# Gated linear recurrence, windowed attention and two MLPs over 544 tokens

A Trainium2 kernel in raw Bass, and a series of changes to it. Each change is traced through the code, then its result is given.

The kernel runs 512 prompt and 32 sample tokens, in column halves of 256 and 288, through a gated linear recurrence, an MLP, windowed attention and a second MLP, with a scaled residual and a layer norm after each. Weights stream through a ring of four stages; for each job the Scalar engine writes a rounded `hi` and the Vector engine subtracts it to get `lo`, counted by `s_whi` and `s_wlo`. Matrix products fill eight PSUM banks as numbered units, and `s_unit`, `s_evA` and `s_evV` count the units written and read. `vecs` holds biases, norm weights, masks and sinks; `acc` holds the residual stream, which Pool scales by `ALPHA`. Nothing is scheduled automatically: the queue order of each engine and explicit semaphore counts order everything.

## The inputs

The reference program's inputs, by name, type and shape:

~~~text
x_prompt: float32 [1, 512, 1024]
x_sample: float32 [8, 4, 1024]
state_lru_h: float32 [1, 8, 1024]
state_lru_conv: float32 [1, 8, 3, 1024]
cache_swa_k: float32 [1, 8, 128, 2, 64]
cache_swa_v: float32 [1, 8, 128, 2, 64]
lru_w_x: float32 [1, 1024, 1024]
lru_b_x: float32 [1, 1024]
lru_w_y: float32 [1, 1024, 1024]
lru_b_y: float32 [1, 1024]
lru_conv_w: float32 [1, 4, 1024]
lru_conv_b: float32 [1, 1024]
lru_w_ga: float32 [1, 8, 128, 128]
lru_b_ga: float32 [1, 8, 128]
lru_w_gi: float32 [1, 8, 128, 128]
lru_b_gi: float32 [1, 8, 128]
lru_lam: float32 [1, 1024]
lru_w_out: float32 [1, 1024, 1024]
lru_b_out: float32 [1, 1024]
swa_w_qkv: float32 [1, 1024, 1280]
swa_b_qkv: float32 [1, 1280]
swa_sinks: float32 [1, 16]
swa_w_o: float32 [1, 1024, 1024]
swa_b_o: float32 [1, 1024]
mlp_w_up: float32 [2, 1024, 4096]
mlp_w_down: float32 [2, 4096, 1024]
ln1_g: float32 [2, 1024]
ln1_b: float32 [2, 1024]
ln2_g: float32 [2, 1024]
ln2_b: float32 [2, 1024]
~~~

## The kernel

This version passes the check below. Parts that the changes do not touch are left out, as marked.

~~~python
import numpy as np
import concourse.bass as bass
from concourse import mybir
from contextlib import ExitStack
F32 = mybir.dt.float32
F32R = mybir.dt.float32r
ALU = mybir.AluOpType
ACT = mybir.ActivationFunctionType
AX = mybir.AxisListType
D = 1024
SEQ, DEC_B, DEC_T = 512, 8, 4
NS = DEC_B * DEC_T
TOK = SEQ + NS
KT = D // 128
DFF = 4 * D
CHUNKS = DFF // 512
WIN = 128
NB = SEQ // WIN
NKV, GRP, HD = 2, 8, 64
CONV = 4
ALPHA = float(4.0 ** 0.25)
EPS = 1e-5
GELU_IN = 1.0 / 0.044715
GELU_OUT = 0.044715 * float(np.sqrt(2.0 / np.pi))
NEG = -1.0e30
HALF = [(0, 256), (256, TOK - 256)]
HW = TOK - 256
VEC = {}
# ... lines 29 to 35 left out
NVEC = _at
def step_width(T):
    return WIN + NS if T == 16 else (WIN if T < 4 else 2 * WIN)
def tile_pos(L, h, m):
    return 16 * L + 8 * h + m
BESIDE = [(2,), (3, 4), (5, 6), (7,)]
STAGES = 4
SLOTS = 8
BANKS = 8
def build(nc, xp_t, xs_t, vec, w_y, w_x, w_ga, w_gi, w_out, w_qkv, w_o, w_up, w_down,
          ck_t, cache_k, cache_v, y_t, small, k_p, v_p, k_s, v_s):
    ctx = ExitStack()
    with ctx:
# ... lines 49 to 114 left out
        bank = ctx.enter_context(nc.psum_tensor("bank", [128, BANKS, 512], F32))
        def sem(name):
            return ctx.enter_context(nc.semaphore(name))
# ... lines 118 to 151 left out
        def V(name, a=0, n=1):
            at = VEC[name][0]
            return vecs[:, at + a:at + a + n]
# ... lines 155 to 176 left out
        def unit_of(name, L, h, m):
            return mark[(name, L, h, 0 if m < 2 else 2)] + (m if m < 2 else m - 2)
# ... lines 179 to 188 left out
        def read_by(n, who):
            return sum(1 for r in reader[:n] if r == who)
# ... lines 191 to 231 left out
        def next_jobs(s):
            p, h = s // 2, s % 2
            j = (job_at[("pair", p + 1)] if p < 3 else job_at[("o", 0, 0)])[0]
            return range(j, j + 2) if h == 0 else range(j + 2, j + (5 if p < 3 else 4))
        def next_slabs(name):
            return range(job_at[name][0], job_at[name][0] + 4)
# ... lines 238 to 243 left out
        def mixed(T, dst):
            src = bank[:, pv_bank(T), 0:256]
            if T < 16:
                n, i = T // 4, 2 * (T % 4)
                return (dst[:, i:i + 2, WIN * n:WIN * n + WIN],
                        src.rearrange("p (i q) -> p i q", i=2))
            return (dst[:, :, SEQ:TOK].rearrange("p i (b t) -> p b i t", t=DEC_T),
                    src.rearrange("p (b i t) -> p b i t", b=DEC_B, i=KT))
        @block.sync
        def _(sp):
            def load(j, src, i=None, per=0):
                if i is None:
                    if j >= STAGES:
                        sp.wait_ge(s_wlo, j - STAGES + 1)
                else:
                    sp.wait_ge(s_wlo, i * per + (j - STAGES + 1))
                n = int(np.prod(src.shape[1:]))
                dst = stage[:, j % STAGES, 0:n]
# ... lines 262 to 292 left out
            for p in range(4):
# ... lines 294 to 300 left out
                j = job_at[("gates", p)][0]
                sp.wait_ge(s_wlo, j - STAGES + 1)
                dst = stage[:, j % STAGES, 0:512].rearrange("p (b g c) -> p b g c", b=2, g=2)
                for n, w in enumerate((w_ga, w_gi)):
# ... lines 305 to 323 left out
        for j, (kind, _) in enumerate(jobs):
            count[j % STAGES] += 32 if kind == "g" else 16
            arrivals.append(count[j % STAGES])
        def split_targets(j):
            kind, w = jobs[j]
            if kind == "g":
                p = (j - 4) // 5
                return gate_hi[:, p % 2, :], gate_lo[:, p % 2, :], stage[:, j % STAGES, 0:512]
            return w_hi[:, w % SLOTS, :], w_lo[:, w % SLOTS, :], stage[:, j % STAGES, :]
        @block.scalar
        def _(act):
            A = nc.scalar.activation
            seq = [0]
            def ordered(ins):
                seq[0] += 1
                ins.then_inc(s_seqA, 1)
                return seq[0]
            def split(js, i=None, per=0, per_units=0, freed=0):
                for j in js:
                    hi, _, raw = split_targets(j)
                    kind, w = jobs[j]
                    if i is None:
                        act.wait_ge(s_arrived[j % STAGES], arrivals[j])
                        if kind == "w" and w >= SLOTS:
                            act.wait_ge(s_unit, free_at[w - SLOTS])
                        if kind == "g" and j >= 14:
                            act.wait_ge(s_unit, mark[("gate", 2 * ((j - 4) // 5) - 3)] + 4)
                    else:
                        act.wait_ge(s_arrived[j % STAGES], i * (16 * per // STAGES) + arrivals[j])
                        act.wait_ge(s_unit, i * per_units + freed)
                    A(hi, raw, ACT.Copy).then_inc(s_whi, 1)
            def unit(n):
                act.wait_ge(s_unit, n + 1)
                return bank[:, n % BANKS, :]
            def x_split(h, ks=range(4)):
                c0, n = HALF[h]
                for k in ks:
                    if h == 0:
                        act.wait_ge(s_xa[k], 16)
                    elif k == 0:
                        act.wait_ge(s_xb, 32)
                    A(x_hi[:, 2 * k:2 * k + 2, c0:c0 + n], acc[:, 2 * k:2 * k + 2, c0:c0 + n], ACT.Copy)\
                        .then_inc(s_xhi, 1)
            x_split(0, [0])
            late = VEC["sinks"][0]
            act.dma_start(vecs[:, 0:late], vec[:, 0:late]).then_inc(s_vec, 16)
            split([0])
            x_split(0, [1, 2])
            split([1])
            x_split(0, [3])
            split([2, 3])
            act.wait_ge(s_vec, 16)
            act.dma_start(vecs[:, late:NVEC], vec[:, late:NVEC]).then_inc(s_vec, 16)
            def chain(s):
                p, (_, n) = s // 2, HALF[s % 2]
                m0 = mark[("gate", s)]
                if s >= 1:
                    act.wait_ge(s_p, s)
                for t in range(2):
                    m = 2 * p + t
                    A(th_r[:, t, :n], unit(m0 + 2 * t)[:, :n], ACT.Tanh, bias=dv[:, 0, m:m + 1], scale=0.5)\
                        .then_inc(s_evA, 1)
                    A(th_g[:, t, :n], unit(m0 + 2 * t + 1)[:, :n], ACT.Tanh, bias=dv[:, 1, m:m + 1], scale=0.5)\
                        .then_inc(s_evA, 1)
                act.wait_ge(s_evA, read_by(m0 + 4, "A"))
                for t in range(2):
                    m = 2 * p + t
                    last = ordered(A(decay[:, t, :n], th_r[:, t, :n], ACT.Exp, bias=dv[:, 2, m:m + 1],
                                     scale=dv[:, 2, m:m + 1]))
                act.wait_ge(s_seqA, last)
                for t in range(2):
                    m = 2 * p + t
                    last = ordered(A(th_r[:, t, :n], th_r[:, t, :n], ACT.Tanh, bias=dv[:, 3, m:m + 1],
                                     scale=dv[:, 3, m:m + 1]))
                return last
# ... lines 399 to 414 left out
            def gelu_in(s, t):
# ... lines 416 to 418 left out
                if t:
                    act.wait_ge(s_evA, read_by(mark[("y", s)] + 2, "A"))
                    if s >= 1:
                        act.wait_ge(s_gy, s)
                    A(sq[:, :, :n], z[:, s % 2, :, :n], ACT.Square).then_inc(s_gsq, 1)
            def gelu_tanh(s):
                _, n = HALF[s % 2]
                act.wait_ge(s_gin, s + 1)
                A(sq[:, :, :n], sq[:, :, :n], ACT.Tanh, scale=GELU_OUT).then_inc(s_gth, 1)
            for s in range(8):
                _, n = HALF[s % 2]
                act.wait_ge(s_halo, s + 1)
                copy_u(s, 0)
                if s:
                    split(next_jobs(s)[:1])
                copy_u(s, 1)
                if s == 0:
                    x_split(1)
                    split([4])
                    split(next_jobs(s)[:1])
                    act.wait_ge(s_sp, 1)
                    A(tiny[:, 2, :], tiny[:, 1, :], ACT.Exp, scale=-1.0).then_inc(s_spe, 1)
                if s == 1:
                    act.wait_ge(s_dv, 1)
                if s >= 1:
                    gelu_tanh(s - 1)
                if s >= 2:
                    chain_hi(s - 2)
                if s >= 1:
                    last = chain(s - 1)
                act.wait_ge(s_conv, s + 1)
                if s >= 1:
                    act.wait_ge(s_unit, mark[("gate", s - 1)] + 4)
                A(xc_hi[:, :, :n], xc[s % 2][:, :, :n], ACT.Copy).then_inc(s_xchi, 1)
                if s >= 2:
                    act.wait_ge(s_plo, s - 1)
                gelu_in(s, 0)
                if s >= 1:
                    chain_root(s - 1, last)
                gelu_in(s, 1)
                split(next_jobs(s)[1:])
            chain_hi(6)
            split(range(job_at[("o", 0, 1)][0], job_at[("o", 0, 1)][0] + 4))
            gelu_tanh(7)
            chain_root(7, chain(7))
            chain_hi(7)
            def square(L, h, m):
                c0, n = HALF[h]
                pos = tile_pos(L, h, m)
                act.wait_ge(s_s1, pos + 1)
                if pos >= 2:
                    act.wait_ge(s_s2, pos - 1)
                A(sqt[:, pos % 2, :n], acc[:, m, c0:c0 + n], ACT.Square).then_inc(s_sqt, 1)
            def norm_stats(L, h):
                _, n = HALF[h]
                m0 = mark[("ln", L, h)]
                idx = 2 * L + h
                if idx:
                    act.wait_ge(s_xhat, 4 * idx)
                A(mean[:, :n], unit(m0)[:, :n], ACT.Copy).then_inc(s_evA, 1)
                act.wait_ge(s_var, idx + 1)
                A(rstd[:, :n], msq[:, :n], ACT.Sqrt).then_inc(s_std, 1)
            def norm_apply(L, h, beside=lambda t: None):
                c0, n = HALF[h]
                idx = 2 * L + h
                for k in range(KT):
# ... lines 485 to 487 left out
                    if L < 3:
                        A(x_hi[:, k, c0:c0 + n], xhat, ACT.Identity, bias=b, scale=g).then_inc(s_yhi, 1)
                        if 8 * idx + k >= 2:
                            act.wait_ge(s_ylo, 8 * idx + k - 1)
                        A(y_tmp[:, k % 2, :n], xhat, ACT.Identity, bias=b, scale=g).then_inc(s_y, 1)
                    elif k % 2 == 0:
                        A(xhat, xhat, ACT.Identity, bias=b, scale=g).then_inc(s_yout[0], 1)
                    if k % 2:
                        beside(k // 2)
            def tiles(L, early, late):
                def beside(t):
                    for m in BESIDE[t]:
                        square(L, 1, m)
                    split(late[t:t + 1])
                for m in range(KT):
                    split(early[m:m + 1])
                    square(L, 0, m)
                square(L, 1, 0)
                square(L, 1, 1)
                norm_stats(L, 0)
                norm_apply(L, 0, beside)
            def up(l, q, c=0, i=0):
# ... lines 510 to 514 left out
                A(relu[:, q % 2, :n], bank[:, n0 % BANKS, :n], ACT.Relu).then_inc(s_evA, 1)
                act.wait_ge(s_evA, i * 8 + read_by(n0 + 1, "A"))
                A(m_hi[:, q % 4, c0:c0 + n], relu[:, q % 2, :n], ACT.Square).then_inc(s_hhi, 1)
            def mlp(l):
                j0 = job_at[("mlp", l)][0]
                split(range(j0 + 4, j0 + 6))
                norm_stats(2 * l, 1)
                def beside(t):
                    up(l, t)
                    split(range(j0 + 6 + t, min(j0 + 7 + t, j0 + 8)))
                norm_apply(2 * l, 1, beside)
                for q in range(4, 8):
                    up(l, q)
                with act.Fori(0, CHUNKS - 1) as i:
                    split(range(j0 + 8, j0 + 12), i, 8, 24, mark[("loop", l)])
                    for q in range(8):
                        if q % 2 == 0:
                            split([j0 + 12 + q // 2], i, 8, 24, mark[("loop", l)] + 16)
                        up(l, q, 1, i)
                tiles(2 * l + 1, next_slabs(("qkv", 0)) if l == 0 else (), ())
# ... lines 535 to 570 left out
            def exponentials(T):
                w = step_width(T)
                act.wait_ge(s_max, T + 1)
                for e in range(4):
                    pr = probs[:, T % 3, e, 0:w]
                    ordered(A(pr, pr, ACT.Exp, bias=stat[:, T % 2, 1, e:e + 1], accum_out=stat[:, T % 2, 2, e:e + 1]))
                A(stat[:, T % 2, 4, :], stat[:, T % 2, 3, :], ACT.Exp).then_inc(s_exp, 1)
            exponentials(0)
            qkv(2, 0, range(2))
            qkv(2, 1, range(2))
            for it in range(17 + 2):
                if it + 1 < 17:
                    exponentials(it + 1)
                if it < 17:
                    act.wait_ge(s_pt, it + 1)
                    if it >= 2:
                        act.wait_ge(s_pv, it - 1)
                    ins = A(probs_t[:, it % 2, 0, :], bank[:, trans_bank(0), :], ACT.Copy)
                    if step_width(it) > WIN:
# ... lines 590 to 593 left out
                if it >= 2:
                    act.wait_ge(s_pv, it - 1)
                    dst, src = mixed(it - 2, x_hi)
                    A(dst, src, ACT.Copy).then_inc(s_ohi, 1)
# ... lines 598 to 604 left out
        def _(dve):
            vt = nc.vector
            seq = [0]
            def ordered(ins):
                seq[0] += 1
                ins.then_inc(s_seqV, 1)
                dve.wait_ge(s_seqV, seq[0])
            def split(js, i=None, per=0):
                for j in js:
                    hi, lo, raw = split_targets(j)
                    dve.wait_ge(s_whi, j + 1 if i is None else i * per + (j + 1))
                    vt.tensor_tensor(lo, raw, hi.bitcast(F32), ALU.subtract).then_inc(s_wlo, 1)
            def unit(n):
                dve.wait_ge(s_unit, n + 1)
                return bank[:, n % BANKS, :]
            def x_split(h, ks=range(4)):
                c0, n = HALF[h]
                for k in ks:
                    dve.wait_ge(s_xhi, 4 * h + k + 1)
                    vt.tensor_tensor(x_lo[:, 2 * k:2 * k + 2, c0:c0 + n], acc[:, 2 * k:2 * k + 2, c0:c0 + n],
                                     x_hi[:, 2 * k:2 * k + 2, c0:c0 + n].bitcast(F32), ALU.subtract).then_inc(s_xlo, 1)
            vt.memset(ones[:, :], 1.0 / D).then_inc(s_const, 1)
            vt.memset(zeros[:, :], 0.0).then_inc(s_const, 1)
            vt.memset(tiny[:, 6, :], 0.0).then_inc(s_hsq, 2)
            vt.memset(tiny[:, 7, :], 0.0).then_inc(s_hlo, 2)
            x_split(0, [0])
            split([0])
            x_split(0, [1, 2])
            split([1])
            x_split(0, [3])
            split([2, 3])
            def derive():
                lam = V("lam", 0, KT)
                ordered(vt.tensor_scalar(tiny[:, 0, :], lam, -1.0, None, ALU.mult))
                vt.tensor_tensor(tiny[:, 1, :], tiny[:, 0, :], lam, ALU.max).then_inc(s_sp, 1)
                vt.tensor_scalar(dv[:, 0, :], V("b_ga", 0, KT), 0.5, None, ALU.mult)
                vt.tensor_scalar(dv[:, 1, :], V("b_gi", 0, KT), 0.5, None, ALU.mult)
                vt.tensor_scalar(dv[:, 4, :], V("b_qkv", 2, KT), HD ** -0.5, None, ALU.mult)
                for L in range(3):
                    vt.tensor_scalar(dv[:, 5 + L, :], V("ln_g", L * KT, KT), ALPHA, None, ALU.mult)
                    if L == 1:
                        vt.scalar_tensor_tensor(dv[:, 8 + L, :], V("ln_b", L * KT, KT), ALPHA, V("b_o", 0, KT),
                                                ALU.mult, ALU.add)
                    else:
                        vt.tensor_scalar(dv[:, 8 + L, :], V("ln_b", L * KT, KT), ALPHA, None, ALU.mult)
                dve.wait_ge(s_spe, 1)
                e, zz, z2, f = (tiny[:, k, :] for k in (2, 3, 4, 5))
                ordered(vt.tensor_scalar(zz, e, 2.0, None, ALU.add))
                ordered(vt.reciprocal(z2, zz))
                ordered(vt.tensor_tensor(zz, e, z2, ALU.mult))
                ordered(vt.tensor_tensor(z2, zz, zz, ALU.mult))
                ordered(vt.tensor_scalar(f, z2, 1.0 / 15.0, None, ALU.mult))
                for k in (13, 11, 9, 7, 5, 3):
                    ordered(vt.scalar_tensor_tensor(f, f, 1.0 / k, z2, ALU.add, ALU.mult))
                ordered(vt.scalar_tensor_tensor(f, f, 1.0, zz, ALU.add, ALU.mult))
                ordered(vt.tensor_scalar(f, f, 2.0, None, ALU.mult))
                ordered(vt.tensor_scalar(tiny[:, 0, :], tiny[:, 0, :], 0.0, None, ALU.max))
                ordered(vt.tensor_tensor(f, f, tiny[:, 0, :], ALU.add))
                ordered(vt.tensor_scalar(dv[:, 3, :], f, 2.0, None, ALU.mult))
                vt.tensor_scalar(dv[:, 2, :], f, -4.0, None, ALU.mult).then_inc(s_dv, 1)
            def halo(s):
                p, h = s // 2, s % 2
                if s:
                    dve.wait_ge(s_conv, s)
                if h == 0:
                    vt.memset(u[:, :, 0:3], 0.0).then_inc(s_halo, 1)
                else:
                    at = VEC["conv_state"][0] + 2 * p * DEC_B * 3
                    state = vecs[:, at:at + 2 * DEC_B * 3].rearrange("p (t b k) -> p t b k", t=2, b=DEC_B)
                    for t in range(2):
                        seq[0] += 1
                        vt.tensor_copy(us[:, t, :, 0:3], state[:, t]).then_inc(s_seqV, 1)
                    vt.tensor_copy(u[:, :, 0:3], u[:, :, 256:259]).then_inc(s_halo, 1)
            def gated(s):
                _, n = HALF[s % 2]
                dve.wait_ge(s_evA, read_by(mark[("gate", s)] + 4, "A"))
                vt.scalar_tensor_tensor(th_g[:, :, :n], th_g[:, :, :n], 1.0, xc[s % 2][:, :, :n], ALU.add, ALU.mult)\
                    .then_inc(s_gated, 1)
            def recur(s):
                p, h = s // 2, s % 2
                c0, n = HALF[h]
                dve.wait_ge(s_root, s + 1)
                dve.wait_ge(s_gated, s + 1)
                ordered(vt.scalar_tensor_tensor(th_r[:, :, :n], decay[:, :, :n], 1.0, th_r[:, :, :n],
                                                ALU.add, ALU.mult))
                ordered(vt.scalar_tensor_tensor(th_g[:, :, :n], th_r[:, :, :n], 0.5, th_g[:, :, :n],
                                                ALU.mult, ALU.mult))
                if h == 1:
                    first = slice(256, n, DEC_T)
                    h0 = V("h0", 2 * p * DEC_B, 2 * DEC_B).rearrange("p (t b) -> p t b", t=2)
                    t3 = tiny[:, 6:8, :]
                    ordered(vt.tensor_tensor(t3, decay[:, :, first], h0, ALU.mult))
                    ordered(vt.tensor_tensor(th_g[:, :, first], th_g[:, :, first], t3, ALU.add))
                    ordered(vt.memset(decay[:, :, first], 0.0))
                for t in range(2):
                    m = 2 * p + t
                    init = 0.0 if h == 0 else out_small[:, m, 0:1]
                    ins = vt.tensor_tensor_scan(th_r[:, t, :n], decay[:, t, :n], th_g[:, t, :n], init,
                                                ALU.mult, ALU.add)
                    ins.then_inc(s_scan, 1)
                dve.wait_ge(s_scan, 2 * s + 2)
                for t in range(2):
                    m = 2 * p + t
                    seq[0] += 1
                    vt.tensor_copy(out_small[:, m, 0:1], th_r[:, t, 255:256]).then_inc(s_seqV, 1)
                    if h == 1:
                        seq[0] += 1
                        vt.tensor_copy(out_small[:, m, 1:9], th_r[:, t, 256 + DEC_T - 1:n:DEC_T]).then_inc(s_seqV, 1)
                dve.wait_ge(s_gy, s + 1)
                vt.scalar_tensor_tensor(z[:, s % 2, :, :n], th_r[:, :, :n], 0.5, z[:, s % 2, :, :n],
                                        ALU.mult, ALU.mult).then_inc(s_p, 1)
            def gelu_out(s):
                _, n = HALF[s % 2]
                dve.wait_ge(s_gth, s + 1)
                vt.scalar_tensor_tensor(z[:, s % 2, :, :n], sq[:, :, :n], 1.0, z[:, s % 2, :, :n], ALU.add, ALU.mult)\
                    .then_inc(s_gy, 1)
            halo(0)
            dve.wait_ge(s_vec, 16)
            for s in range(8):
                p, h = s // 2, s % 2
                c0, n = HALF[h]
                if s == 0:
                    x_split(1)
                    split([4])
                split(next_jobs(s)[:1])
                if s:
                    gelu_out(s - 1)
                xcs = xc[s % 2]
                dve.wait_ge(s_conv0, s + 1)
                for k in range(1, CONV):
# ... lines 735 to 748 left out
                            ins.then_inc(s_seqV, 1)
                    if k < CONV - 1:
                        dve.wait_ge(s_seqV, seq[0])
                if h == 1:
                    for t in range(2):
                        m = 2 * p + t
                        rows = out_small[:, m, 9:36].rearrange("p (b k) -> p b k", k=3)
                        seq[0] += 2
                        vt.tensor_copy(rows[:, 0, :], u[:, t, 256:259]).then_inc(s_seqV, 1)
                        vt.tensor_copy(rows[:, 1:9, :], us[:, t, :, DEC_T:DEC_T + 3]).then_inc(s_seqV, 1)
                if s < 7:
                    halo(s + 1)
                if s == 0:
                    derive()
                    dve.wait_ge(s_vec, 32)
                if s:
                    gated(s - 1)
                    recur(s - 1)
                dve.wait_ge(s_gsq, s + 1)
                vt.scalar_tensor_tensor(sq[:, :, :n], sq[:, :, :n], GELU_IN, z[:, s % 2, :, :n], ALU.add, ALU.mult)\
                    .then_inc(s_gin, 1)
                split(next_jobs(s)[1:])
            split(range(job_at[("o", 0, 1)][0], job_at[("o", 0, 1)][0] + 4))
            gelu_out(7)
            gated(7)
            recur(7)
            def tile_done(L, h, m, src, n_read):
                c0, n = HALF[h]
                if n_read > 8:
                    dve.wait_ge(s_evV, n_read - 8)
                vt.tensor_tensor(acc[:, m, c0:c0 + n], src[:, :n], acc[:, m, c0:c0 + n], ALU.add)\
                    .then_inc(s_evV, 1)
                pos = tile_pos(L, h, m)
                dve.wait_ge(s_evV, n_read)
                if pos:
                    dve.wait_ge(s_s1, pos)
                s1 = sums[h][0]
                vt.tensor_tensor(s1[:, :n], acc[:, m, c0:c0 + n], zeros[:, :n] if m == 0 else s1[:, :n], ALU.add)\
                    .then_inc(s_s1, 1)
            def norm_stats(L, h):
                _, n = HALF[h]
                m0 = mark[("ln", L, h)]
                idx = 2 * L + h
                dve.wait_ge(s_evA, read_by(m0 + 1, "A"))
                ordered(vt.tensor_tensor(msq[:, :n], mean[:, :n], mean[:, :n], ALU.mult))
                vt.tensor_tensor(msq[:, :n], unit(m0 + 1)[:, :n], msq[:, :n], ALU.subtract).then_inc(s_evV, 1)
                dve.wait_ge(s_evV, read_by(m0 + 2, "V"))
                vt.tensor_scalar(msq[:, :n], msq[:, :n], 0.0, EPS, ALU.max, ALU.add).then_inc(s_var, 1)
            def norm_apply(L, h, beside=lambda t: None):
                c0, n = HALF[h]
# ... lines 799 to 803 left out
                def low(k):
# ... lines 805 to 807 left out
                    vt.tensor_tensor(x_lo[:, k, c0:c0 + n], y_tmp[:, k % 2, :n],
                                     x_hi[:, k, c0:c0 + n].bitcast(F32), ALU.subtract).then_inc(s_ylo, 1)
                for t in range(2):
                    seq[0] += 1
                    vt.tensor_tensor(pair(acc, t), pair(acc, t), wide(mean), ALU.subtract).then_inc(s_seqV, 1)
                dve.wait_ge(s_std, idx + 1)
                ordered(vt.reciprocal(rstd[:, :n], rstd[:, :n]))
# ... lines 815 to 824 left out
            def add_tile(name, L, h, m):
                n0 = unit_of(name, L, h, m)
                tile_done(L, h, m, unit(n0), read_by(n0 + 1, "V"))
            def tiles(name, L, early, late):
                def beside(t):
                    if t:
                        split(late[t - 1:t])
                    for m in BESIDE[t]:
                        add_tile(name, L, 1, m)
                for m in range(KT):
                    add_tile(name, L, 0, m)
                    if m % 2:
                        split(early[m // 2:m // 2 + 1])
                add_tile(name, L, 1, 0)
                add_tile(name, L, 1, 1)
                norm_stats(L, 0)
                norm_apply(L, 0, beside)
                split(late[3:])
            def up(l, q, c=0, i=0):
                c0, n = HALF[q // 4]
                n0 = mark[("up", l)] + 24 * c + q
                t0 = (CHUNKS * l + c) * 8 + q
                dve.wait_ge(s_evA, i * 8 + read_by(n0 + 1, "A"))
                dve.wait_ge(s_hlo, i * 8 + (t0 + 1))
                vt.tensor_tensor(h_sq[:, q % 2, :n], relu[:, q % 2, :n], relu[:, q % 2, :n], ALU.mult)\
# ... lines 850 to 852 left out
                vt.tensor_tensor(m_lo[:, q % 4, c0:c0 + n], h_sq[:, q % 2, :n],
                                 m_hi[:, q % 4, c0:c0 + n].bitcast(F32), ALU.subtract).then_inc(s_hlo, 1)
            def mlp(l):
                j0 = job_at[("mlp", l)][0]
                split(range(j0 + 4, j0 + 6))
                norm_stats(2 * l, 1)
                def beside(t):
                    if t:
                        up(l, t - 1)
                        split(range(j0 + 5 + t, min(j0 + 6 + t, j0 + 8)))
                norm_apply(2 * l, 1, beside)
                for q in range(3, 8):
                    up(l, q)
                dve.wait_ge(s_res, 8 * (4 * l + 2))
                with dve.Fori(0, CHUNKS - 1) as i:
                    for q in range(16):
                        c0, n = HALF[q // 8]
                        n0 = mark[("loop", l)] + q
                        if q % 4 == 0:
                            split([j0 + 8 + q // 4], i, 8)
                        dve.wait_ge(s_unit, i * 24 + (n0 + 1))
                        dve.wait_ge(s_evV, i * 16 + (read_by(n0, "V") - 8))
                        vt.tensor_tensor(acc[:, q % 8, c0:c0 + n], bank[:, n0 % BANKS, :n],
                                         acc[:, q % 8, c0:c0 + n], ALU.add).then_inc(s_evV, 1)
                    for q in range(8):
                        if q % 2 == 0:
                            split([j0 + 12 + q // 2], i, 8)
                        up(l, q, 1, i)
                tiles("down", 2 * l + 1, next_slabs(("qkv", 0)) if l == 0 else (), ())
# ... lines 882 to 890 left out
            def mask_max(T):
# ... lines 892 to 898 left out
                if T < 16:
                    mk = V("mask", 2 * WIN - w, w).rearrange("p (o c) -> p o c", o=1).broadcast_to([128, 4, w])
                    vt.tensor_tensor(pr, src, mk, ALU.add).then_inc(s_sm, 1)
                else:
                    mk = V("mask_rows", 0, 2 * w).rearrange("p (b c) -> p b c", b=2)
# ... lines 904 to 913 left out
                seq[0] += 1
                vt.tensor_tensor(st[:, 3, :], sink, st[:, 0, :], ALU.subtract).then_inc(s_seqV, 1)
                vt.tensor_scalar(st[:, 1, :], st[:, 0, :], -1.0, None, ALU.mult).then_inc(s_max, 1)
            def denominators(T):
# ... lines 918 to 931 left out
            mask_max(1)
            denominators(0)
            for it in range(17 + 2):
                if it + 2 < 17:
                    mask_max(it + 2)
                if it + 1 < 17:
                    denominators(it + 1)
                if it >= 2:
                    dve.wait_ge(s_ohi, it - 1)
                    dst, src = mixed(it - 2, x_lo)
                    hi, _ = mixed(it - 2, x_hi)
                    vt.tensor_tensor(dst, src, hi.bitcast(F32), ALU.subtract).then_inc(s_olo, 1)
                if it % 2 == 0 and it < 16:
                    split([oj + it // 2])
            dve.wait_ge(s_res, 8 * 4)
            tiles("o", 2, (), next_slabs(("mlp", 1)))
            mlp(1)
            norm_stats(3, 1)
            norm_apply(3, 1)
        @block.gpsimd
        def _(pool):
            pt = nc.gpsimd
            seq = [0]
            pool.wait_ge(s_vec, 16)
            def residual0(h):
                c0, n = HALF[h]
                for k in range(KT):
                    pool.wait_ge(s_xlo, 4 * h + k // 2 + 1)
                    ins = pt.tensor_scalar(acc[:, k, c0:c0 + n], acc[:, k, c0:c0 + n], ALPHA, V("b_out", k),
                                           ALU.mult, ALU.add)
                    if k < KT - 1:
                        ins.then_inc(s_seqP, 1)
                ins.then_inc(s_res0, 1)
            residual0(0)
            def low_product(s):
                p, (c0, n) = s // 2, HALF[s % 2]
                pool.wait_ge(s_phi, s + 1)
                pt.tensor_tensor(m_lo[:, 2 * p:2 * p + 2, c0:c0 + n], z[:, s % 2, :, :n],
                                 m_hi[:, 2 * p:2 * p + 2, c0:c0 + n].bitcast(F32), ALU.subtract).then_inc(s_plo, 1)
            for s in range(8):
                p, h = s // 2, s % 2
                c0, n = HALF[h]
                pool.wait_ge(s_evA, read_by(mark[("x", s)] + 2, "A"))
                if s >= 2:
                    pool.wait_ge(s_gated, s - 1)
                    pool.wait_ge(s_xclo, s - 1)
                xcs = xc[s % 2]
                for t in range(2):
# ... lines 980 to 985 left out
                                               us[:, t, :, 0:DEC_T], V("conv_w", m), V("conv_b", m),
                                               ALU.mult, ALU.add)
                    if t == 0:
                        ins.then_inc(s_seqP, 1)
                ins.then_inc(s_conv0, 1)
                if s >= 2:
                    low_product(s - 2)
                pool.wait_ge(s_xchi, s + 1)
                if s:
                    pool.wait_ge(s_unit, mark[("gate", s - 1)] + 4)
                pt.tensor_tensor(xc_lo[:, :, :n], xcs[:, :, :n], xc_hi[:, :, :n].bitcast(F32), ALU.subtract)\
                  .then_inc(s_xclo, 1)
                if s == 0:
                    residual0(1)
            low_product(6)
            low_product(7)
            def add_square(L, h, m):
                _, n = HALF[h]
                pos = tile_pos(L, h, m)
                s2 = sums[h][1]
                pool.wait_ge(s_sqt, pos + 1)
                if pos:
                    pool.wait_ge(s_s2, pos)
                pt.tensor_tensor(s2[:, :n], sqt[:, pos % 2, :n], zeros[:, :n] if m == 0 else s2[:, :n], ALU.add)\
                  .then_inc(s_s2, 1)
            def centre(L, h):
                c0, n = HALF[h]
                pool.wait_ge(s_evA, read_by(mark[("ln", L, h)] + 1, "A"))
                for t in (2, 3):
                    pair = acc[:, 2 * t:2 * t + 2, c0:c0 + n]
                    wide = mean[:, 0:n].rearrange("p (o n) -> p o n", o=1).broadcast_to([128, 2, n])
                    pt.tensor_tensor(pair, pair, wide, ALU.subtract).then_inc(s_cent, 1)
            def residual(L, h):
                c0, n = HALF[h]
                idx = 2 * L + h
                for k in range(KT):
                    a = acc[:, k, c0:c0 + n]
                    if L < 3:
                        pool.wait_ge(s_y, 8 * idx + k + 1)
                        pt.tensor_scalar(a, a, dv[:, 5 + L, k:k + 1], dv[:, 8 + L, k:k + 1], ALU.mult, ALU.add)\
                          .then_inc(s_res, 1)
                    elif k % 2:
                        pool.wait_ge(s_xhat, 4 * idx + k // 2 + 1)
                        pt.tensor_scalar(a, a, V("ln_g", L * KT + k), V("ln_b", L * KT + k), ALU.mult, ALU.add)\
                          .then_inc(s_yout[1], 1)
            def tiles(L):
                for pos in range(2 * KT):
                    if pos == KT + 2:
                        centre(L, 0)
                    add_square(L, pos // KT, pos % KT)
# ... lines 1036 to 1039 left out
            def mlp(l):
                after_tiles(2 * l)
                tiles(2 * l + 1)
                after_tiles(2 * l + 1)
            tiles(0)
            pool.dma_start(kc_t[:, :, :], ck_t).then_inc(s_cache, 16)
            pool.dma_start(vc[:, :, :], cache_v.rearrange("b s c -> s b c")).then_inc(s_cache, 16)
            pool.dma_start(k_s[:, 0:WIN - DEC_T, :], cache_k[:, DEC_T:WIN, :]).then_inc(s_kept, 16)
            pool.dma_start(v_s[:, 0:WIN - DEC_T, :], cache_v[:, DEC_T:WIN, :]).then_inc(s_kept, 16)
            pool.dma_start(small, out_small[:, :, :]).then_inc(s_kept, 16)
            mlp(0)
            pool.wait_ge(s_tokc, 3)
            pool.dma_start(k_p, k_tok[:, :]).then_inc(s_kept, 16)
            pool.dma_start(v_p, v_tok[:, NB - 1, :]).then_inc(s_kept, 16)
            for n, dst in ((0, k_s), (1, v_s)):
                for b in range(DEC_B):
                    pool.dma_start(dst[b, WIN - DEC_T:WIN, :], kv_new[DEC_T * b:DEC_T * b + DEC_T, n, :])\
                        .then_inc(s_kept, 16)
            tiles(2)
            mlp(1)
        @block.tensor
        def _(pe):
            mm = nc.tensor.matmul
            def free_bank(n):
                prev = n - BANKS
                if prev >= floor[0]:
                    who = reader[prev]
                    pe.wait_ge(s_evA if who == "A" else s_evV, read_by(prev + 1, who))
            floor = [0]
            def product(n, width, pieces):
                out = bank[:, n % BANKS, :width]
# ... lines 1071 to 1076 left out
            def slab(w0, k, off):
                s = (w0 + k) % SLOTS
                return w_hi[:, s, off:off + 128], w_lo[:, s, off:off + 128]
            def act_cols(hi, lo, k, h):
                c0, n = HALF[h]
                return hi[:, k, c0:c0 + n], lo[:, k, c0:c0 + n]
            def pair_unit(n, w0, t, h):
                free_bank(n)
                product(n, HALF[h][1], [(*slab(w0, k // 4, 256 * (k % 4) + 128 * t), *act_cols(x_hi, x_lo, k, h))
                                        for k in range(KT)])
            def quad_pieces(w0, t, h, hi=x_hi, lo=x_lo):
                return [(*slab(w0, k // 2, 512 * (k % 2) + 128 * t), *act_cols(hi, lo, k, h)) for k in range(KT)]
            def down_pieces(w0, m, h):
                return [(*slab(w0, k, 128 * m), *act_cols(m_hi, m_lo, k, h)) for k in range(4)]
            def gates(s):
                p, h = s // 2, s % 2
                n = HALF[h][1]
                pe.wait_ge(s_wlo, job_at[("gates", p)][0] + 1)
                pe.wait_ge(s_xclo, s + 1)
                for t in range(2):
# ... lines 1097 to 1102 left out
            def norm_sums(L, h):
                _, n = HALF[h]
                n0 = mark[("ln", L, h)]
                pe.wait_ge(s_s1, tile_pos(L, h, 7) + 1)
                free_bank(n0)
                mm(bank[:, n0 % BANKS, :n], ones[:, :], sums[h][0][:, :n], start=True, stop=True).then_inc(s_unit, 1)
# ... lines 1109 to 1130 left out
            for s in range(8):
# ... lines 1132 to 1139 left out
                else:
                    if s == 1:
                        pe.wait_ge(s_xlo, 8)
                    pe.wait_ge(s_wlo, j + 2)
                    for t in range(2):
                        pair_unit(mark[("x", s)] + t, w0, t, h)
                if s:
                    gates(s - 1)
                pe.wait_ge(s_wlo, j + 4)
                for t in range(2):
                    pair_unit(mark[("y", s)] + t, w0 + 2, t, h)
            gates(7)
            def project(l, between={}):
                L = 2 * l
                src = (m_hi, m_lo) if l == 0 else (x_hi, x_lo)
                for h in range(2):
                    for m in range(KT):
                        j, w0 = job_at[("o", l, m // 4)]
                        if l == 0 and h == 0 and m < 4:
                            if m == 0:
                                pe.wait_ge(s_wlo, j + 4)
                                n0 = unit_of("o", L, 0, 0)
                                group_by_k(range(n0, n0 + 4), 0, lambda t: quad_pieces(w0, t, 0, *src),
                                           lambda k: ((s_plo, (1, 3, 5, 7)[k // 2]),))
                            continue
                        if h == 0 and m % 4 == 0:
                            pe.wait_ge(s_wlo, j + 4)
                        if (h, m) == (1, 2):
                            norm_sums(L, 0)
# ... lines 1169 to 1178 left out
            def mlp(l):
                j0, w0 = job_at[("mlp", l)]
                u0, loop0 = mark[("up", l)], mark[("loop", l)]
                v0, a0 = read_by(loop0, "V"), read_by(loop0, "A")
                t0 = 8 * CHUNKS * l
                idx = 4 * l
                for h in range(2):
                    group_by_k(range(u0 + 4 * h, u0 + 4 * h + 4), h, lambda t: quad_pieces(w0, t, h),
                               lambda k: ((s_wlo, j0 + k // 2 + 1), (s_ylo, 8 * (idx + h) + k + 1)),
                               (lambda: norm_sums(2 * l, 1)) if h == 0 else None)
                with pe.Fori(0, CHUNKS - 1) as i:
                    pe.wait_ge(s_wlo, i * 8 + (j0 + 8))
                    for q in range(16):
                        h, m = q // 8, q % 8
                        if m == 0:
                            pe.wait_ge(s_hlo, i * 8 + (t0 + 4 * h + 6))
                        if q < 8:
                            pe.wait_ge(s_evA, i * 8 + (a0 - 7 + q))
                        else:
                            pe.wait_ge(s_evV, i * 16 + (v0 + q - 7))
                        product(loop0 + q, HALF[h][1], down_pieces(w0 + 4, m, h))
                    pe.wait_ge(s_wlo, i * 8 + (j0 + 12))
                    for q in range(8):
                        pe.wait_ge(s_evV, i * 16 + (v0 + q + 9))
                        product(loop0 + 16 + q, HALF[q // 4][1], quad_pieces(w0, q % 4, q // 4))
                L = 2 * l + 1
                pe.wait_ge(s_wlo, j0 + 8 * CHUNKS)
                for h in range(2):
                    pe.wait_ge(s_hlo, t0 + 8 * (CHUNKS - 1) + 4 * h + 6)
                    for m in range(KT):
                        if (h, m) == (1, 2):
                            norm_sums(L, 0)
                        n0 = unit_of("down", L, h, m)
                        free_bank(n0)
                        product(n0, HALF[h][1], down_pieces(w0 + 4, m, h))
# ... lines 1214 to 1325 left out
def kernel(x_prompt, x_sample, state_lru_h, state_lru_conv, cache_swa_k, cache_swa_v,
# ... lines 1327 to 1341 left out
    def tiles(a):
        a = a.reshape(-1, a.shape[-1] // 128, 128)
        return a.transpose(2, 0, 1).reshape(128, -1)
    def tiles_first(a):
        return a.reshape(-1, KT, 128).transpose(2, 1, 0).reshape(128, -1)
# ... lines 1347 to 1381 left out
    args = [nc.dram_tensor(k, v.shape, mybir.dt.from_np(v.dtype), kind="ExternalInput").ap()
            for k, v in arrays.items()]
    args += [nc.dram_tensor(k, s, F32, kind="ExternalOutput").ap() for k, s in outs.items()]
# ... lines 1385 to 1396 left out
~~~

## The check

Each version is built for the chip and then run in the instruction-level simulator with its race detector on. The run must end, and the outputs must be finite and agree with the reference within bounds. A version can fail by a data race (a PSUM bank conflict among them), a semaphore race, a deadlock, NaN or inf, wrong values, a read of memory that it has not written, or a refusal by the build. The simulator fills memory that was never written with NaN and refuses most reads of bytes that still belong to an earlier tile.

## Change 1, to the kernel above

~~~diff
--- before.py
+++ after.py
@@ -364,16 +364,16 @@
                         act.wait_ge(s_xb, 32)
                     A(x_hi[:, 2 * k:2 * k + 2, c0:c0 + n], acc[:, 2 * k:2 * k + 2, c0:c0 + n], ACT.Copy)\
                         .then_inc(s_xhi, 1)
+            act.dma_start(vecs[:, :], vec).then_inc(s_vec, 16)
             x_split(0, [0])
-            late = VEC["sinks"][0]
-            act.dma_start(vecs[:, 0:late], vec[:, 0:late]).then_inc(s_vec, 16)
             split([0])
             x_split(0, [1, 2])
             split([1])
             x_split(0, [3])
             split([2, 3])
-            act.wait_ge(s_vec, 16)
-            act.dma_start(vecs[:, late:NVEC], vec[:, late:NVEC]).then_inc(s_vec, 16)
+            act.wait_ge(s_sp, 1)
+            A(tiny[:, 2, :], tiny[:, 1, :], ACT.Exp, scale=-1.0).then_inc(s_spe, 1)
+            act.wait_ge(s_dv, 1)
             def chain(s):
                 p, (_, n) = s // 2, HALF[s % 2]
                 m0 = mark[("gate", s)]
@@ -627,41 +627,41 @@
             vt.memset(zeros[:, :], 0.0).then_inc(s_const, 1)
             vt.memset(tiny[:, 6, :], 0.0).then_inc(s_hsq, 2)
             vt.memset(tiny[:, 7, :], 0.0).then_inc(s_hlo, 2)
+            dve.wait_ge(s_vec, 16)
+            lam = V("lam", 0, KT)
+            ordered(vt.tensor_scalar(tiny[:, 0, :], lam, -1.0, None, ALU.mult))
+            vt.tensor_tensor(tiny[:, 1, :], tiny[:, 0, :], lam, ALU.max).then_inc(s_sp, 1)
+            vt.tensor_scalar(dv[:, 0, :], V("b_ga", 0, KT), 0.5, None, ALU.mult)
+            vt.tensor_scalar(dv[:, 1, :], V("b_gi", 0, KT), 0.5, None, ALU.mult)
+            vt.tensor_scalar(dv[:, 4, :], V("b_qkv", 2, KT), HD ** -0.5, None, ALU.mult)
+            for L in range(3):
+                vt.tensor_scalar(dv[:, 5 + L, :], V("ln_g", L * KT, KT), ALPHA, None, ALU.mult)
+                if L == 1:
+                    vt.scalar_tensor_tensor(dv[:, 8 + L, :], V("ln_b", L * KT, KT), ALPHA, V("b_o", 0, KT),
+                                            ALU.mult, ALU.add)
+                else:
+                    vt.tensor_scalar(dv[:, 8 + L, :], V("ln_b", L * KT, KT), ALPHA, None, ALU.mult)
             x_split(0, [0])
             split([0])
             x_split(0, [1, 2])
             split([1])
             x_split(0, [3])
             split([2, 3])
-            def derive():
-                lam = V("lam", 0, KT)
-                ordered(vt.tensor_scalar(tiny[:, 0, :], lam, -1.0, None, ALU.mult))
-                vt.tensor_tensor(tiny[:, 1, :], tiny[:, 0, :], lam, ALU.max).then_inc(s_sp, 1)
-                vt.tensor_scalar(dv[:, 0, :], V("b_ga", 0, KT), 0.5, None, ALU.mult)
-                vt.tensor_scalar(dv[:, 1, :], V("b_gi", 0, KT), 0.5, None, ALU.mult)
-                vt.tensor_scalar(dv[:, 4, :], V("b_qkv", 2, KT), HD ** -0.5, None, ALU.mult)
-                for L in range(3):
-                    vt.tensor_scalar(dv[:, 5 + L, :], V("ln_g", L * KT, KT), ALPHA, None, ALU.mult)
-                    if L == 1:
-                        vt.scalar_tensor_tensor(dv[:, 8 + L, :], V("ln_b", L * KT, KT), ALPHA, V("b_o", 0, KT),
-                                                ALU.mult, ALU.add)
-                    else:
-                        vt.tensor_scalar(dv[:, 8 + L, :], V("ln_b", L * KT, KT), ALPHA, None, ALU.mult)
-                dve.wait_ge(s_spe, 1)
-                e, zz, z2, f = (tiny[:, k, :] for k in (2, 3, 4, 5))
-                ordered(vt.tensor_scalar(zz, e, 2.0, None, ALU.add))
-                ordered(vt.reciprocal(z2, zz))
-                ordered(vt.tensor_tensor(zz, e, z2, ALU.mult))
-                ordered(vt.tensor_tensor(z2, zz, zz, ALU.mult))
-                ordered(vt.tensor_scalar(f, z2, 1.0 / 15.0, None, ALU.mult))
-                for k in (13, 11, 9, 7, 5, 3):
-                    ordered(vt.scalar_tensor_tensor(f, f, 1.0 / k, z2, ALU.add, ALU.mult))
-                ordered(vt.scalar_tensor_tensor(f, f, 1.0, zz, ALU.add, ALU.mult))
-                ordered(vt.tensor_scalar(f, f, 2.0, None, ALU.mult))
-                ordered(vt.tensor_scalar(tiny[:, 0, :], tiny[:, 0, :], 0.0, None, ALU.max))
-                ordered(vt.tensor_tensor(f, f, tiny[:, 0, :], ALU.add))
-                ordered(vt.tensor_scalar(dv[:, 3, :], f, 2.0, None, ALU.mult))
-                vt.tensor_scalar(dv[:, 2, :], f, -4.0, None, ALU.mult).then_inc(s_dv, 1)
+            dve.wait_ge(s_spe, 1)
+            e, zz, z2, f = (tiny[:, k, :] for k in (2, 3, 4, 5))
+            ordered(vt.tensor_scalar(zz, e, 2.0, None, ALU.add))
+            ordered(vt.reciprocal(z2, zz))
+            ordered(vt.tensor_tensor(zz, e, z2, ALU.mult))
+            ordered(vt.tensor_tensor(z2, zz, zz, ALU.mult))
+            ordered(vt.tensor_scalar(f, z2, 1.0 / 15.0, None, ALU.mult))
+            for k in (13, 11, 9, 7, 5, 3):
+                ordered(vt.scalar_tensor_tensor(f, f, 1.0 / k, z2, ALU.add, ALU.mult))
+            ordered(vt.scalar_tensor_tensor(f, f, 1.0, zz, ALU.add, ALU.mult))
+            ordered(vt.tensor_scalar(f, f, 2.0, None, ALU.mult))
+            ordered(vt.tensor_scalar(tiny[:, 0, :], tiny[:, 0, :], 0.0, None, ALU.max))
+            ordered(vt.tensor_tensor(f, f, tiny[:, 0, :], ALU.add))
+            ordered(vt.tensor_scalar(dv[:, 3, :], f, 2.0, None, ALU.mult))
+            vt.tensor_scalar(dv[:, 2, :], f, -4.0, None, ALU.mult).then_inc(s_dv, 1)
             def halo(s):
                 p, h = s // 2, s % 2
                 if s:
@@ -719,7 +719,6 @@
                 vt.scalar_tensor_tensor(z[:, s % 2, :, :n], sq[:, :, :n], 1.0, z[:, s % 2, :, :n], ALU.add, ALU.mult)\
                     .then_inc(s_gy, 1)
             halo(0)
-            dve.wait_ge(s_vec, 16)
             for s in range(8):
                 p, h = s // 2, s % 2
                 c0, n = HALF[h]
@@ -758,9 +757,6 @@
                         vt.tensor_copy(rows[:, 1:9, :], us[:, t, :, DEC_T:DEC_T + 3]).then_inc(s_seqV, 1)
                 if s < 7:
                     halo(s + 1)
-                if s == 0:
-                    derive()
-                    dve.wait_ge(s_vec, 32)
                 if s:
                     gated(s - 1)
                     recur(s - 1)
@@ -963,6 +959,7 @@
                         ins.then_inc(s_seqP, 1)
                 ins.then_inc(s_res0, 1)
             residual0(0)
+            residual0(1)
             def low_product(s):
                 p, (c0, n) = s // 2, HALF[s % 2]
                 pool.wait_ge(s_phi, s + 1)
@@ -995,8 +992,6 @@
                     pool.wait_ge(s_unit, mark[("gate", s - 1)] + 4)
                 pt.tensor_tensor(xc_lo[:, :, :n], xcs[:, :, :n], xc_hi[:, :, :n].bitcast(F32), ALU.subtract)\
                   .then_inc(s_xclo, 1)
-                if s == 0:
-                    residual0(1)
             low_product(6)
             low_product(7)
             def add_square(L, h, m):
~~~

The change loads `vecs` with one early transfer, moves the body of `derive()` ahead of the loop with a second copy of its `Exp`, and calls `residual0(1)` right after `residual0(0)`. Two things are to be checked: whether the `s_xlo` counts `residual0(1)` awaits are reachable before Pool first raises `s_conv0`, and whether the in-loop `Exp` into `tiny[:, 2, :]` is ordered after the Vector engine's reads of it.

`residual0(1)` awaits `s_xlo` of `4 * h + k // 2 + 1`, that is 5 to 8. The Vector engine raises these in `x_split(1)` of pass 0, ahead of `dve.wait_ge(s_conv0, s + 1)`. That call needs `s_xhi` of 5 to 8 from the Scalar engine's `x_split(1)`, which awaits `s_xb` and stands behind the copies of the "x" units that Pool's convolution itself consumes. None of this needs `s_conv0`, so the counts are reachable. They also follow both reads of the unscaled `acc`, and with the in-loop call gone each column is scaled once.

The Vector engine reads `tiny[:, 2, :]` as `e` in two `ordered` instructions, and `s_dv` is raised by the last instruction of the moved block. The Scalar engine passes `act.wait_ge(s_dv, 1)` before its loop, so the in-loop `Exp` writes after those reads; `s_spe` ends at 2 against one wait for 1. The wait on `s_dv` also puts the Scalar engine's later reads of `vecs` behind the transfer, since the Vector engine awaits `s_vec` first. Start-up has no circle: the transfer is issued first, and jobs 0 to 3 load without a wait on `s_wlo`.

Verdict: it passes the check.

Result: the version passed the check.

## Change 2, on top of change 1

~~~diff
--- before.py
+++ after.py
@@ -435,11 +435,8 @@
                 if s == 0:
                     x_split(1)
                     split([4])
+                    act.wait_ge(s_dv, 1)
                     split(next_jobs(s)[:1])
-                    act.wait_ge(s_sp, 1)
-                    A(tiny[:, 2, :], tiny[:, 1, :], ACT.Exp, scale=-1.0).then_inc(s_spe, 1)
-                if s == 1:
-                    act.wait_ge(s_dv, 1)
                 if s >= 1:
                     gelu_tanh(s - 1)
                 if s >= 2:
~~~

The change drops the in-loop `s_sp` wait and `Exp` from the Scalar engine, and moves its in-loop `s_dv` wait from the second pass to the first. Two things are to be checked: whether the `Exp` ahead of the loop alone supplies the `tiny[:, 2, :]` and `s_spe` count the Vector engine needs, and whether `s_dv` can reach 1 without Scalar work that follows the moved wait.

The Vector engine has one wait on the count, `dve.wait_ge(s_spe, 1)`, ahead of its two reads of `e`, which is `tiny[:, 2, :]`. Ahead of its loop the Scalar engine passes `act.wait_ge(s_sp, 1)` and issues the `Exp` that writes this row and raises `s_spe` to 1. `s_sp` comes from the Vector engine's `tensor_tensor` into `tiny[:, 1, :]`, queued before its `x_split(0, [0])`. One `Exp` therefore supplies both the data and the count.

`s_dv` is raised once, by the write of `dv[:, 2, :]` before the Vector engine's loop. Up to there that engine awaits, besides its own `s_seqV`, `s_vec` of 16, `s_xhi` of 1 to 4, `s_whi` of 1 to 4 and `s_spe` of 1. The Scalar engine's transfer, four `x_split` copies, four `split` copies and `Exp` supply these, and all stand ahead of its pre-loop `act.wait_ge(s_dv, 1)`. That wait is met without any loop work. The semaphore never falls, so the moved wait in pass 0 is already true, and `chain(0)` in pass 1 still reads `dv` behind it.

Verdict: it passes the check.

Result: the version passed the check.

## Change 3, on top of change 2

~~~diff
--- before.py
+++ after.py
@@ -364,8 +364,9 @@
                         act.wait_ge(s_xb, 32)
                     A(x_hi[:, 2 * k:2 * k + 2, c0:c0 + n], acc[:, 2 * k:2 * k + 2, c0:c0 + n], ACT.Copy)\
                         .then_inc(s_xhi, 1)
-            act.dma_start(vecs[:, :], vec).then_inc(s_vec, 16)
             x_split(0, [0])
+            late = VEC["sinks"][0]
+            act.dma_start(vecs[:, 0:late], vec[:, 0:late]).then_inc(s_vec, 16)
             split([0])
             x_split(0, [1, 2])
             split([1])
~~~

The change replaces the single transfer of all of `vecs` with a transfer of columns `0:late`, issued after `x_split(0, [0])`. Two things are to be checked: whether the Vector engine's opening wait on `s_vec` can be met with the transfer issued at this later point, and whether every column of `vecs` that any engine reads, including those from `late` on, is written by some transfer.

The Vector engine runs its memsets and then stops at `dve.wait_ge(s_vec, 16)`. The Scalar engine now runs `x_split(0, [0])` before issuing the transfer, and that awaits only `s_xa[0]`. No `lo` subtraction can have happened by then, since `split([0])` is queued later on the Scalar engine, and the loads of jobs 0 to 3 need no `s_wlo`. The input arrives, the transfer is issued, and its 16 increments release the Vector engine. This place holds.

`late` is `VEC["sinks"][0]`, so the transfer stops just before the first column of "sinks". The version it starts from filled `vecs[:, :]` with one transfer, which this diff removes, and its second transfer and the wait for 32 were already gone. Columns `late:NVEC` are thus never written, and no wait holds the run back. Attention reads the sinks: `mask_max` computes `vt.tensor_tensor(st[:, 3, :], sink, st[:, 0, :], ALU.subtract)`. The simulator refuses such a read of unwritten `vecs`.

Verdict: it reads memory that it has not written, or goes out of bounds.

Result: the version read memory that it had not written, or went out of bounds.

~~~text
RuntimeError: Attempt to read data for sbuf tensor vecs_57 (id: 14) accessed memory that's uninitialized
~~~

## Change 4, to the kernel above

~~~diff
--- before.py
+++ after.py
@@ -465,7 +465,7 @@
             def square(L, h, m):
                 c0, n = HALF[h]
                 pos = tile_pos(L, h, m)
-                act.wait_ge(s_s1, pos + 1)
+                act.wait_ge(s_evV, read_by(unit_of("down" if L % 2 else "o", L, h, m) + 1, "V"))
                 if pos >= 2:
                     act.wait_ge(s_s2, pos - 1)
                 A(sqt[:, pos % 2, :n], acc[:, m, c0:c0 + n], ACT.Square).then_inc(s_sqt, 1)
@@ -941,8 +941,7 @@
                     dst, src = mixed(it - 2, x_lo)
                     hi, _ = mixed(it - 2, x_hi)
                     vt.tensor_tensor(dst, src, hi.bitcast(F32), ALU.subtract).then_inc(s_olo, 1)
-                if it % 2 == 0 and it < 16:
-                    split([oj + it // 2])
+            dve.wait_ge(s_wlo, oj + 8)
             dve.wait_ge(s_res, 8 * 4)
             tiles("o", 2, (), next_slabs(("mlp", 1)))
             mlp(1)
@@ -1055,6 +1054,11 @@
                 for b in range(DEC_B):
                     pool.dma_start(dst[b, WIN - DEC_T:WIN, :], kv_new[DEC_T * b:DEC_T * b + DEC_T, n, :])\
                         .then_inc(s_kept, 16)
+            pool.wait_ge(s_wlo, job_at[("o", 1, 0)][0])
+            for j in range(job_at[("o", 1, 0)][0], job_at[("o", 1, 0)][0] + 8):
+                hi, lo, raw = split_targets(j)
+                pool.wait_ge(s_whi, j + 1)
+                pt.tensor_tensor(lo, raw, hi.bitcast(F32), ALU.subtract).then_inc(s_wlo, 1)
             tiles(2)
             mlp(1)
         @block.tensor
~~~

The change makes `square` wait on `s_evV` instead of `s_s1`, and moves the eight `lo` subtractions from `job_at[("o", 1, 0)][0]` from the Vector engine to Pool. Two things are to be checked: whether the `s_evV` count in `square` implies that tile's sum is in `acc`, and whether Pool's waits on `s_wlo` and `s_whi` keep `s_wlo` in job order without a cycle.

`tile_done` writes `acc[:, m, c0:c0 + n]` with the addition that raises `s_evV`, and its `n_read` is `read_by(n0 + 1, "V")` for `unit_of(name, L, h, m)`. `square` now awaits the same expression, with "o" for even `L` and "down" for odd, as in `tiles("o", 2, ...)` and `tiles("down", 2 * l + 1, ...)`. The Vector engine puts just this count, `dve.wait_ge(s_evV, n_read)`, before its own read of the sum for `s1`. The sum is therefore in `acc`; the two reads may overlap, and `s_s2` still guards `sqt`.

Let J be `job_at[("o", 1, 0)][0]`. Pool waits for `s_wlo` of J, so all earlier jobs are done, then for each j waits for `s_whi` of j + 1 and raises `s_wlo` to j + 1. The Vector engine's next `split` stands behind its wait for `oj + 8`, so job order holds. `lo` of j needs `hi` of j, which needs load j and, through `free_at[w - SLOTS]`, products of older slabs; load j needs `s_wlo` of j − 3, the `lo` of j − 4. The index falls on each round, so no circle closes.

Verdict: it passes the check.

Result: the version passed the check.

## Change 5, on top of change 4

~~~diff
--- before.py
+++ after.py
@@ -941,7 +941,8 @@
                     dst, src = mixed(it - 2, x_lo)
                     hi, _ = mixed(it - 2, x_hi)
                     vt.tensor_tensor(dst, src, hi.bitcast(F32), ALU.subtract).then_inc(s_olo, 1)
-            dve.wait_ge(s_wlo, oj + 8)
+                if it % 2 == 0 and it < 16:
+                    split([oj + it // 2])
             dve.wait_ge(s_res, 8 * 4)
             tiles("o", 2, (), next_slabs(("mlp", 1)))
             mlp(1)
~~~

The change restores the Vector engine's `split([oj + it // 2])` in the attention loop in place of its `s_wlo` wait, while Pool's loop over the eight jobs stays. Two things are to be checked: whether each job's `lo` slot in `w_lo` is written by one engine with no unordered second write, and whether every `s_wlo` count that loads and matmuls await still stands for that many finished jobs.

Let J be `job_at[("o", 1, 0)][0]`. The restored `split([oj + it // 2])` makes the Vector engine write `lo` for jobs J to J + 7, at `it` of 0, 2, up to 14. Pool's loop still covers `range(J, J + 8)`. For job J both wait for `s_whi` of J + 1, and `split_targets(J)` hands both the same slot `w_lo[:, w % SLOTS, :]`. Pool's `pool.wait_ge(s_wlo, J)` is met once job J − 1 is finished, so it orders Pool behind the Vector engine's earlier jobs only. No semaphore stands between the two writes for job J, and that is a data race on `w_lo`.

Each of the eight jobs now raises `s_wlo` twice, 16 increments for 8 jobs. When job J has been done by both engines the count is J + 2, which a load reads as job J + 1 being finished too: `sp.wait_ge(s_wlo, j - STAGES + 1)` would let job J + 5 overwrite that job's stage. This second fault begins only with the second write of job J, which the race detector refuses first.

Verdict: it fails with a data race.

Result: the version failed with a data race.

~~~text
RaceCondition: Single-core race (core 0)
WRITE(w_lo_50) without proper synchronization with prior op WRITE(w_lo_50) which is DVE instruction #750, but this WRITE is only synchronized with DVE instructions through #738.
Prior Instruction I-3117 : DVE TensorTensor wait:S[slab_hi_done]>=103 out=[dt.float32r@w_lo_50_set+2048:[[8192, 128], [1, 1024]]] in=[dt.float32@stage_51_set+2048:[[4096, 128], [1, 1024]], dt.float32@w_hi_49_set+2048:[[8192, 128], [1, 1024]]] op=AluOpType.subtract  update:S[slab_lo_done]++1
Current Instruction I-4375 :  PL TensorTensor wait:S[slab_hi_done]>=103 out=[dt.float32r@w_lo_50_set+2048:[[8192, 128], [1, 1024]]] in=[dt.float32@stage_51_set+2048:[[4096, 128], [1, 1024]], dt.float32@w_hi_49_set+2048:[[8192, 128], [1, 1024]]] op=AluOpType.subtract  update:S[slab_lo_done]++1
~~~
